# A change to a kernel

A Trainium2 kernel in raw Bass. Each change is traced through the code before it is run; then its result is given, and at the end why.

## The inputs

From the reference program:

~~~python
D_MODEL = 1024
BATCH = 1
SEQ = 256
DEPTH = 1
DEC_BATCH = 1
DEC_SEQ = 1024
PAST_LEN = 256
GRID_W = 64
N_HEADS = 8
HEAD_DIM = 64
V_DIM = 2 * HEAD_DIM
ATTN_WIDTH = N_HEADS * V_DIM
D_HYENA = D_MODEL // 2
HYENA_ORDER = 2
FILTER_EMB = 33
FILTER_HIDDEN = 64
D_FF = 4 * D_MODEL
ROPE_THETA = 10000.0
EPS = 1e-6
Q_BLOCK = 128
DECAY_TARGET = 1e-2
FAST_DECAY_PCT = 0.3
SLOW_DECAY_PCT = 1.5
Q_COLS = N_HEADS * 2 * HEAD_DIM
K_COLS = N_HEADS * 2 * HEAD_DIM
V_COLS = N_HEADS * V_DIM
HY_COLS = 3 * D_HYENA
GATE_COLS = 2 * D_MODEL
IN_COLS = Q_COLS + K_COLS + V_COLS + HY_COLS + GATE_COLS
SPLITS = (Q_COLS, Q_COLS + K_COLS, Q_COLS + K_COLS + V_COLS, Q_COLS + K_COLS + V_COLS + HY_COLS)
kernel_name = "diff_hyena_prefix_dit_step"
~~~

The reference program's inputs, by name, type and shape:

~~~text
x_prompt: float32 [1, 256, 1024]
x_sample: float32 [1, 1024, 1024]
cache_k: float32 [1, 1, 256, 8, 2, 64]
cache_v: float32 [1, 1, 256, 8, 128]
c: float32 [1, 1024]
c_ctx: float32 [1024]
w_ada: float32 [1, 1024, 6144]
b_ada: float32 [1, 6144]
norm1_g: float32 [1, 1024]
norm2_g: float32 [1, 1024]
w_in: float32 [1, 1024, 6656]
lam_q1: float32 [1, 64]
lam_k1: float32 [1, 64]
lam_q2: float32 [1, 64]
lam_k2: float32 [1, 64]
attn_subln_g: float32 [1, 128]
conv_w: float32 [1, 3, 1536]
conv_b: float32 [1, 1536]
filt_w1: float32 [1, 33, 64]
filt_b1: float32 [1, 64]
filt_w2: float32 [1, 64, 64]
filt_b2: float32 [1, 64]
filt_w3: float32 [1, 64, 2048]
filt_freq: float32 [1, 64]
hy_bias: float32 [1, 2, 512]
w_br_attn: float32 [1, 1024, 1024]
w_br_hy: float32 [1, 512, 1024]
w_out: float32 [1, 1024, 1024]
w_up: float32 [1, 1024, 4096]
w_down: float32 [1, 4096, 1024]
final_g: float32 [1024]
~~~

## The kernel

This version passes the check below. Parts that the changes do not touch are left out, as marked.

~~~python
from contextlib import ExitStack, contextmanager
import math
import numpy as np
import concourse.bass as bass
from concourse import mybir
F32 = mybir.dt.float32
F32R = mybir.dt.float32r
ALU = mybir.AluOpType
ACT = mybir.ActivationFunctionType
AX = mybir.AxisListType
P = 128
D = 1024
KD = D // P
CTX, LAT, PAST = 256, 1024, 256
T = CTX + LAT
TT = T // P
SEGS = [(0, CTX), (CTX, LAT)]
CHUNKS = [(0, 256), (256, 512), (768, 512)]
NC = len(CHUNKS)
BANKS = 2 * NC
# ... lines 21 to 33 left out
class Room:
# ... lines 35 to 42 left out
    def over(self, name, offset, shape, dt=F32):
        return self.nc.alloc_sbuf_tensor_at(f"{self.name}_{name}", shape, dt, offset=offset)
    def sem(self, name):
        self.sems.append(self.nc.alloc_semaphore(name=f"{self.name}_{name}"))
        return self.sems[-1]
# ... lines 48 to 59 left out
def products(pe, out, w_hi, w_lo, x_hi, x_lo, first, last, loose=False):
    pe.matmul(out, w_hi, x_hi, start=first, stop=False, skip_group_check=loose)
    pe.matmul(out, w_hi, x_lo, start=False, stop=False, skip_group_check=loose)
    return pe.matmul(out, w_lo, x_hi, start=False, stop=last, skip_group_check=loose)
def tiles(c):
    at, m = CHUNKS[c]
# ... lines 66 to 69 left out
CTX_Q, LAT_Q = CTX // P, LAT // P
UNITS = CTX_Q + LAT_Q
KEYS = CTX + PAST + LAT
KEY_LAT = CTX + PAST
# ... lines 74 to 80 stand in the diff
    LOAD_LATE = {0: 2, 5: 1, 6: 2, 7: 1, 8: 1, 10: 2, 11: 1, 12: 1, 15: 1, 16: 1, 17: 1}
    assert sum(ADA_AT) + sum(ADA_LATE.values()) == WITH_ADA == sum(ADA_AT) + sum(LOAD_LATE.values())
    V_ORDER = [(n, t) for n in range(NB) for group in value_groups(n) for t in group]
    QK_O = N_QK * NC
    AHEAD = 2
    with stage(nc, "hd") as st:
        st.clears = True
        first_at = st.place()
        raw = [st.sb(f"raw{s}", [P, KD, P]) for s in range(2)]
        assert st.place() == ahead_at[0]
        st.sb("ahead0", [P, 2 * KD * P])
        assert st.place() == ahead_at[1]
# ... lines 93 to 95 left out
        w_hi, w_lo = (ahead + [later[f"w{x}{s}"] for s in (2, 3)] for x, ahead in (("hi", ahead_hi), ("lo", ahead_lo)))
# ... lines 97 to 107 left out
        next_at = first_weights_at(first_at)
        size = 4 * KD * P
        assert qk_at <= next_at and next_at + 6 * size <= free_to
        next_raw = [st.over(f"nextraw{j}", next_at + j * size, [P, KD, P]) for j in range(2)]
# ... lines 112 to 117 stand in the diff
        (hi_done, lo_done, out_mm, quarter, evac, tables_in, cache_in, new_k_out, prep, rotated, part_h, part_l,
         part_out, cond_in, sigm, silu, ada_dot, fin) = (st.sem(n) for n in (
            "hi_done", "lo_done", "out_mm", "quarter", "evac", "tables_in", "cache_in", "new_k_out", "prep", "rotated",
            "part_h", "part_l", "part_out", "cond_in", "sigm", "silu", "ada_dot", "fin"))
# ... lines 122 to 129 left out
        def _(sp):
# ... lines 131 to 153 left out
            for n in range(N_QK):
# ... lines 155 to 159 left out
                sp.wait_ge(evac, (n + 1) * NC)
# ... lines 161 to 197 left out
        def _(act):
            def weights(j):
                act.wait_ge(raw_in[j % 2], 16 * ((j - AHEAD) // 2 + 1))
                if QUARTERS <= j < N_QK + QUARTERS:
                    act.wait_ge(out_mm, NC * (j - QUARTERS + 1))
# ... lines 203 to 206 left out
                act.activation(w_hi[j % QUARTERS][:], raw[j % 2][:], ACT.Copy).then_inc(hi_done, 1)
# ... lines 208 to 217 left out
            for n in range(N_QK):
# ... lines 219 to 224 left out
                for c, (at, m) in enumerate(CHUNKS):
                    to = at + PAST if n % 2 and c else at
                    act.wait_ge(out_mm, n * NC + c + 1)
                    act.activation(qk[n % 2][:, to:to + m], bank[(n * NC + c) % 8][:, 0:m], ACT.Copy
# ... lines 229 to 238 left out
        def _(pool):
            def weights(j):
                pool.wait_ge(hi_done, j + 1 - AHEAD)
                pool.tensor_tensor(w_lo[j % QUARTERS][:], raw[j % 2][:], w_hi[j % QUARTERS][:], ALU.subtract
                                   ).then_inc(lo_done, 1)
            def rotate(n):
# ... lines 245 to 252 left out
                pool.tensor_tensor(qk[s][:, at], qk[s][:, at], swp[s][:], ALU.add).then_inc(rotated, 1)
# ... lines 254 to 267 left out
        def _(pe):
            for n in range(N_QK):
                s = n % QUARTERS
                if n >= AHEAD:
                    pe.wait_ge(lo_done, n + 1 - AHEAD)
                for c, (at, m) in enumerate(CHUNKS):
                    o = n * NC + c
# ... lines 275 to 280 stand in the diff
            wv_hi, wv_lo = ([w[s][:].rearrange("p (k x) c -> p k (x c)", k=2) for s in range(QUARTERS)]
                            for w in (w_hi, w_lo))
            o = QK_O
            for n in range(NB):
                for group in value_groups(n):
                    pe.wait_ge(evac, o + len(group) - 8)
                    for kq in range(QUARTERS):
                        if group[0] == 0:
                            pe.wait_ge(lo_done, N_QK + n * QUARTERS + kq + 1 - AHEAD)
                        for x, t in enumerate(group):
                            tok = slice(t * P, (t + 1) * P)
                            for kk in range(2):
                                k = 2 * kq + kk
                                mm = products(pe, bank[(o + x) % 8][:], h_hi[:, k, tok], h_lo[:, k, tok],
# ... lines 295 to 301 left out
        def _(dve):
            def lower(n):
                dve.wait_ge(part_h, n + 1)
                dve.tensor_tensor(part_lo[:, 0:width(n)], qk[n % 2][:], part_hi[:, 0:width(n)], ALU.subtract
                                  ).then_inc(part_l, 1)
            def modulation(n):
                dve.wait_ge(wa_in[n % 2], 16 * (n // 2 + 1))
                for seg in range(2):
                    if n or seg:
                        dve.wait_ge(ada_dot, 2 * n + seg)
# ... lines 312 to 317 stand in the diff
            for n in range(N_QK):
                if n >= 2:
                    lower(n - 2)
                for x in range(sum(ADA_AT[:n]), sum(ADA_AT[:n + 1])):
                    modulation(x)
            for n in (N_QK - 2, N_QK - 1):
                lower(n)
# ... lines 325 to 333 left out
            for s in range(2):
                m = dve.tensor_tensor(g.mod[:, FIRST_ADA:ADA_U, s], mod2[:, :, s], g.bada[:, FIRST_ADA:ADA_U],
                                      ALU.add)
# ... lines 337 to 354 left out
def stage_attention(nc, g, h_hi, h_lo, w_hi, w_lo, l0_all, ss_all):
    N = U_U + G_U
    OUTS = N * NC
    FIRST_OUTS = NC
# ... lines 359 to 367 left out
    for part, to in enumerate((slice(CTX, CTX + FOURTH), slice(CTX + 2 * FOURTH - 1, CTX + FOURTH - 1, -1),
                               slice(CTX + 3 * FOURTH, CTX + 4 * FOURTH),
                               slice(CTX + 3 * FOURTH - 1, CTX + 2 * FOURTH - 1, -1))):
# ... lines 371 to 373 left out
    with stage(nc, "at") as st:
# ... lines 375 to 382 left out
        st.sb("first", [P, 4 * KD * P])
# ... lines 384 to 396 left out
        raw_in, qk_in, v_in, gate_out, o_stored, qk, maxed, exped = ([st.sem(f"{n}{s}") for s in range(2)] for n in (
            "raw_in", "qk_in", "v_in", "gate_out", "o_stored", "qk", "maxed", "exped"))
        (hi_done, lo_done, out_mm, evac, cw_in, cleared, middle, left, convolved, conv_out, small, combined, turned,
         moved, pv, o_out, o_squared, hy_v_in) = (st.sem(n) for n in (
# ... lines 401 to 409 left out
        def _(sp):
# ... lines 411 to 425 left out
            for u in range(STEPS):
# ... lines 427 to 430 left out
                if n is not None and n >= U_U:
                    sp.wait_ge(evac, NC * (n + 1))
# ... lines 433 to 456 left out
        def _(pool):
# ... lines 458 to 464 left out
            def weights(j):
                pool.wait_ge(hi_done, j + 1 - AHEAD)
                pool.tensor_tensor(w_lo[j % 2][:], raw[j % 2][:], w_hi[j % 2][:], ALU.subtract).then_inc(lo_done, 1)
# ... lines 468 to 477 left out
        def _(pe):
            def projection():
                for n in range(N):
                    if n >= AHEAD:
                        pe.wait_ge(lo_done, n + 1 - AHEAD)
                    for c, (at, m) in enumerate(THIRDS):
                        if n or c:
                            pe.wait_ge(evac, n * NC + c)
# ... lines 486 to 551 left out
        def _(act):
            def weights(j):
                act.wait_ge(raw_in[j % 2], 16 * ((j - AHEAD) // 2 + 1))
                if j >= 2:
                    act.wait_ge(out_mm, NC * (j - 1))
                act.activation(w_hi[j % 2][:], raw[j % 2][:], ACT.Copy).then_inc(hi_done, 1)
# ... lines 558 to 572 left out
            def weigh_middle(n):
# ... lines 574 to 577 left out
                act.wait_ge(evac, NC * (n + 1))
# ... lines 579 to 625 left out
        def _(dve):
# ... lines 627 to 633 left out
            def combine(u):
# ... lines 635 to 644 left out
                dve.scalar_tensor_tensor(out=a[:, 0:nk], in0=e[1][:, 0:nk], scalar=coef[:], in1=e[0][:, 0:nk],
                                         op0=ALU.mult, op1=ALU.add).then_inc(combined, 1)
            def weigh_left(n):
                dve.wait_ge(middle, n + 1)
                for col, to, m in PIECES[n]:
                    ins = dve.scalar_tensor_tensor(out=conv[:, to], in0=pad[n % 2][:, col - 1:col - 1 + m],
                                                   scalar=cw[:, n, 0:1], in1=conv[:, to], op0=ALU.mult, op1=ALU.add)
                ins.then_inc(left, 1)
            def weigh_right(n):
                dve.wait_ge(left, n + 1)
                for col, to, m in PIECES[n]:
                    ins = dve.scalar_tensor_tensor(out=conv[:, to], in0=pad[n % 2][:, col + 1:col + 1 + m],
                                                   scalar=cw[:, n, 2:3], in1=conv[:, to], op0=ALU.mult, op1=ALU.add)
# ... lines 658 to 684 left out
LAT_FT, CTX_FT = LAT // P, CTX // P
FTILES = LAT_FT + CTX_FT
HALF_T = [LAT // 2 // P, CTX // 2 // P]
# ... lines 688 to 707 left out
    return (ctx + [(LAT_FT, 2)] + [(j, c) for j in odd for c in range(2)] + [(1, 2)]
            + [(j, c) for j in even for c in range(2)])
def filter_runs():
    out = []
# ... lines 712 to 717 stand in the diff
ADA_N = 256
ADA_K = 4
ADA_BLOCKS = FIRST_ADA * P // ADA_N
# ... lines 721 to 723 left out
def stage_head(nc, g, h_hi, h_lo, h_at):
# ... lines 725 to 744 left out
    with stage(nc, "fd") as st:
# ... lines 746 to 755 left out
        at = h_at
# ... lines 757 to 771 left out
        assert at + 2 * HT * half <= h_at + 2 * KD * row
        x_row = [st.over(f"xrow{k}", h_at + (KD + k) * row, [P, T]) for k in range(KD)]
# ... lines 774 to 777 left out
        at = x_at + 4 * NL * CH
# ... lines 779 to 791 left out
        mod_bank = st.bank("mod")
# ... lines 793 to 796 left out
        (net_in, cond_in, w3_in, late_in, decay_c, decay_l, cleared, made_const, sig, done, lam_mm, lam_e, fb_done, net_mm,
         net_pre, net_y, net_h, w3_sum, w3_h, w3_l, f_h, f_l) = (st.sem(x) for x in (
            "net_in", "cond_in", "w3_in", "late_in", "decay_c", "decay_l", "cleared", "made_const", "sig", "done", "lam_mm",
            "lam_e", "fb_done", "net_mm", "net_pre", "net_y", "net_h", "w3_sum", "w3_h", "w3_l", "f_h", "f_l"))
        (taps, mixed, made, split_hi, spec_mm, scaled, crossed, step_done, ada_mm, ada_row, ada_turn, mod_done, a_done,
         nothing) = (st.sem(x) for x in (
            "taps", "mixed", "made", "split_hi", "spec_mm", "scaled", "crossed", "step_done", "ada_mm", "ada_row",
            "ada_turn", "mod_done", "a_done", "nothing"))
        (squared, token_sums, var_done, std_done, rstd_done, spread, r_done, xa_done, shifted, h_h, h_l) = (
            st.sem(x) for x in ("squared", "token_sums", "var_done", "std_done", "rstd_done", "spread", "r_done", "xa_done",
                                "shifted", "h_h", "h_l"))
        low0 = [st.sem(f"low0_{p}") for p in range(PAIRS)]
        low1_ctx, low1_odd, low1_even = (st.sem(f"low1_{n}") for n in ("ctx", "odd", "even"))
        stream_in = [st.sem(f"stream_in{s}") for s in range(STREAM)]
        ada_in = [st.sem(f"ada_in{s}") for s in range(2)]
        row_in = [st.sem(f"row_in{k}") for k in range(KD)]
        tab_in = [st.sem(f"tab_in{s}") for s in range(TAB_SLOTS)]
        stored = [st.sem(f"stored{s}") for s in range(OB)]
        w_in, w_split, w_low = st.sem("w_in"), st.sem("w_split"), st.sem("w_low")
        bias_in = st.sem("bias_in")
        slot = H * half
        w_raw = [st.over(f"wraw{j}", x_at + (NL + H) * half + 4 * KD * P * j, [P, KD, P]) for j in range(2)]
        w_at = [x_at + slot, x_at + 2 * slot]
        w_hi, w_lo = ([st.over(f"w{x}{j}", w_at[j] + i * 4 * KD * P, [P, KD, P], F32R) for j in range(2)]
# ... lines 821 to 830 left out
        def home(o, p):
            return eo[PAIR_HOME[PAIR_ORDER.index((o, p))]]
# ... lines 833 to 856 left out
        def unit_end(m):
            return m // M * R + RUN_AT[m % M + 1]
# ... lines 859 to 896 left out
        def _(sp):
# ... lines 898 to 954 left out
            for u in range(CTX_UNITS, M):
# ... lines 956 to 960 left out
                if u >= ROWS_FROM and u != ODD_UNITS:
                    sp.wait_ge(made, len(PAIR_ORDER))
                    k = 2 * (u - ROWS_FROM - (u > ODD_UNITS))
                    for k in range(k, min(k + 2, KD)):
                        sp.dma_start(x_row[k][:], g.d["xT"][k]).then_inc(row_in[k], 16)
# ... lines 966 to 974 left out
        def _(pool):
            def load_table(m):
                used = slice(0, len(operands(m % M)))
# ... lines 978 to 985 stand in the diff
                pool.wait_ge(split_hi, i + 1)
                pool.tensor_tensor(lo_of(x), src, hi_of(x), ALU.subtract).then_inc(low, 1)
            def first_lows(p):
                for i in range(FIRST_AT[p], FIRST_AT[p + 1]):
                    lower(i, low0[p])
# ... lines 991 to 1002 left out
            for u in range(CTX_UNITS, M):
                next_table(u)
                if u == CTX_UNITS + 1:
                    for i in range(CTX_AT, ODD_AT):
                        lower(i, low1_ctx)
                if ODD_UNITS <= u < ODD_UNITS + 4:
                    at = ODD_AT + 2 * (u - ODD_UNITS)
                    for i in range(at, at + 2):
                        lower(i, low1_odd)
            for u in range(M):
                next_table(M + u)
                for i in range(EVEN_AT + 2 * u, min(EVEN_AT + 2 * u + 2, len(SPLITS))):
                    lower(i, low1_even)
                if u >= ODD_UNITS and u - ODD_UNITS < len(POOL_LOWS):
                    k = POOL_LOWS[u - ODD_UNITS]
                    pool.wait_ge(h_h, k + 1)
                    pool.tensor_tensor(h_lo[:, k], x_row[k][:], h_hi[:, k], ALU.subtract).then_inc(h_l, 1)
            for j in range(2):
                pool.wait_ge(w_split, j + 1)
                pool.tensor_tensor(w_lo[j][:], w_raw[j][:], w_hi[j][:], ALU.subtract).then_inc(w_low, 1)
# ... lines 1023 to 1025 left out
        def _(pe):
# ... lines 1027 to 1077 left out
            def unit(m):
# ... lines 1079 to 1092 left out
                for i, part in enumerate(parts):
# ... lines 1094 to 1098 left out
                    mm.then_inc(spec_mm, 1)
# ... lines 1100 to 1167 left out
        def _(act):
# ... lines 1169 to 1189 left out
            def first_split(p):
                act.wait_ge(made, PAIR_ORDER.index((0, p)) + 1)
# ... lines 1192 to 1196 left out
            def scale(x):
                act.wait_ge(spec_mm, x + 1)
# ... lines 1199 to 1204 left out
            def odd_split(p):
                act.wait_ge(made, PAIR_ORDER.index((1, p)) + 1)
# ... lines 1207 to 1209 left out
            def shift(k):
# ... lines 1211 to 1219 left out
                act.wait_ge(shifted, POOL_LOWS.index(k) + 1)
                act.activation(h_hi[:, k], dst[:], ACT.Copy).then_inc(h_h, 1)
# ... lines 1222 to 1275 left out
            act.wait_ge(made, PAIR_ORDER.index((1, 0)) + 1)
# ... lines 1277 to 1283 left out
            act.wait_ge(spec_mm, ODD_DONE)
# ... lines 1285 to 1296 left out
            act.wait_ge(spec_mm, R)
# ... lines 1298 to 1301 left out
            for u in range(CTX_UNITS, M):
# ... lines 1303 to 1309 left out
                if u == M - 3:
                    act.wait_ge(w_in, 32)
                    for j in range(2):
                        act.activation(w_hi[j][:], w_raw[j][:], ACT.Copy).then_inc(w_split, 1)
        @block.vector
        def _(dve):
# ... lines 1316 to 1325 left out
            def sine_argument(n, i):
# ... lines 1327 to 1329 left out
                step(dve.tensor_scalar(n_[:, cols], y[:, cols], 1 / (2 * math.pi), ROUND, ALU.mult, ALU.add))
                step(dve.tensor_scalar(n_[:, cols], n_[:, cols], -ROUND, None, ALU.add))
                step(dve.scalar_tensor_tensor(out=y[:, cols], in0=n_[:, cols], scalar=-TWO_PI_HI, in1=y[:, cols],
                                              op0=ALU.mult, op1=ALU.add))
                step(dve.scalar_tensor_tensor(out=y[:, cols], in0=n_[:, cols], scalar=-TWO_PI_LO, in1=y[:, cols],
                                              op0=ALU.mult, op1=ALU.add))
                dve.tensor_scalar(y[:, cols], y[:, cols], PI_F, -PI_F, ALU.min, ALU.max).then_inc(net_y, 1)
            def w3_sums(o):
                dve.tensor_tensor(w3[0:HID, o], w3_raw[0:HID, 0, o], w3_raw[0:HID, 1, o], ALU.add)
# ... lines 1339 to 1343 left out
            def pair(s):
# ... lines 1345 to 1359 left out
                if lat:
# ... lines 1361 to 1368 left out
                    for i in range(2):
                        dve.tensor_tensor(out[:, 2 * i], t[:, 2 * i], t[:, 2 * i + 1], ALU.add)
# ... lines 1371 to 1383 left out
            def modulations():
                for s in range(2):
                    ins = dve.tensor_tensor(g.mod[:, 0:FIRST_ADA, s], pm[:, :, s], g.bada[:, 0:FIRST_ADA], ALU.add)
# ... lines 1387 to 1389 left out
                for s in range(2):
                    ins = dve.scalar_tensor_tensor(out=a[:, :, s], in0=g.mod[:, KD:2 * KD, s], scalar=1.0, in1=g.n1[:],
                                                   op0=ALU.add, op1=ALU.mult)
                ins.then_inc(a_done, 1)
            def cross(m):
# ... lines 1395 to 1397 left out
                dve.wait_ge(spec_mm, x + 1)
# ... lines 1399 to 1402 left out
                dve.scalar_tensor_tensor(out=ob[x % OB][:], in0=bank_of(x)[:], scalar=wf[:, w:w + 1], in1=high[:],
                                         op0=ALU.mult, op1=ALU.add)
                w, op = (w, ALU.subtract) if c == 0 else (FTILES + w, ALU.add)
                dve.scalar_tensor_tensor(out=high[:], in0=bank_of(x)[:], scalar=wf[:, w:w + 1], in1=high[:],
                                         op0=ALU.mult, op1=op).then_inc(crossed, 1)
            def multiply(k):
                dve.wait_ge(row_in[k], 16)
                for s, (at, m) in enumerate(SEGS):
                    x = x_row[k][:, at:at + m]
                    ins = dve.scalar_tensor_tensor(out=x, in0=x, scalar=a[:, k, s:s + 1], in1=acc[:, at:at + m],
                                                   op0=ALU.mult, op1=ALU.mult)
# ... lines 1414 to 1420 stand in the diff
                ins.then_inc(h_l, 1)
            dve.wait_ge(net_in, 64)
            dve.tensor_scalar(fb[:], vec[:, 0:2], vec[:, 2:3], None, ALU.mult).then_inc(fb_done, 1)
            dve.wait_ge(sig, 1)
# ... lines 1425 to 1429 left out
            const(dve.tensor_reduce(lam_s[:], lam_p[:], AX.X, ALU.add))
# ... lines 1431 to 1436 left out
            const(dve.scalar_tensor_tensor(out=g.neg_lam[:], in0=lam_x[:, 1:2], scalar=-LAM_INIT, in1=lam_x[:, 0:1],
                                           op0=ALU.add, op1=ALU.subtract))
# ... lines 1439 to 1457 left out
            dve.tensor_scalar(r[:], p_sum, 1.0 / D, EPS, ALU.mult, ALU.add).then_inc(var_done, 1)
# ... lines 1459 to 1482 left out
            cross(M + ODD_UNITS + 1)
            lower(0)
            cross(M + ODD_UNITS + 2)
# ... lines 1486 to 1495 stand in the diff
    else:
        at = mirror * (CTX // 2) + (tile - HALF_T[0]) * P
    return slice(at, at + P)
def folded_columns(mirror, tile):
    if tile >= HALF_T[0]:
        at = (tile - HALF_T[0]) * P
# ... lines 1502 to 1505 left out
    first = LAT // 2 - 1 - tile // 2 * P if tile % 2 else tile // 2 * P
    if mirror:
        first = LAT - 1 - first
    first += CTX
    return slice(first, first + P) if tile % 2 == mirror else slice(first, first - P, -1)
# ... lines 1511 to 1543 left out
def stage_hyena(nc, g, z, v_at):
    JOBS = [(mirror, tile) for tile in range(HT) for mirror in range(2)]
    LAT_JOBS = 2 * HALF_T[0]
    with stage(nc, "hy") as st:
# ... lines 1548 to 1569 left out
        (runs, folded, fold_hi, fold_lo, fwd_read, g_ready, g_hi, g_lo, p_copied, even_read, butterflied, odd_low, q_read,
         zdone, v_turned, z_moved, x1_in, x1_turned, early_in, gs_low) = (st.sem(x) for x in names)
        tab_in = [st.sem(f"tab_in{s}") for s in range(TAB_SLOTS)]
        spec_in = [st.sem(f"spec_in{s}") for s in range(2)]
# ... lines 1574 to 1606 left out
        def _(pe):
# ... lines 1608 to 1639 left out
            def forward(o, x, c, tiles, last):
# ... lines 1641 to 1644 left out
                first = 0 if j < LAT_FT else HALF_T[0]
# ... lines 1646 to 1674 left out
            def inverse(o, i, x):
# ... lines 1676 to 1692 left out
                for out, g_tiles, first, last in n_runs:
                    for tile in g_tiles:
                        if i == 0 or i == HALF_T[0]:
                            pe.wait_ge(gs_low if half else g_lo, o * FTILES + F_ORDER.index(tile) + 1)
# ... lines 1697 to 1821 left out
        def _(dve):
            def fold(n):
# ... lines 1824 to 1830 left out
                dve.tensor_tensor(scr[n % 2][:, 0], z[0][:, i], z[1][:, i], ALU.add)
# ... lines 1832 to 1840 left out
            def even_sums(o, pair):
# ... lines 1842 to 1847 left out
                for k, read in enumerate((a_c, b_s)):
                    dve.wait_ge(p_copied, 5 * o + 2 * pair + k + 1)
                    dve.tensor_tensor(sums[2 * k], read[:], p_sb[k][:], ALU.add)
# ... lines 1851 to 1853 left out
            def odd_tile(o, i):
                n = o * HT + i
                b_p, b_q = (bank[b] for b in ODD_BANKS[o][i])
                if i == HALF_T[0]:
                    dve.wait_ge(runs, (o + 1) * RUNS)
                    dve.wait_ge(p_copied, 5 * o + 5)
                    dve.tensor_tensor(z[0][:, i], p_sb[0][:], b_q[:], ALU.add)
# ... lines 1861 to 1864 left out
                dve.tensor_tensor(z[0][:, i], b_p[:], sums[i % 2], ALU.add)
                dve.tensor_tensor(q, b_q[:], sums[2 + i % 2], ALU.add).then_inc(q_read, 1)
                dve.wait_ge(q_read, n + 1)
                dve.tensor_tensor(z[1][:, i], z[0][:, i], q, ALU.subtract)
                dve.tensor_tensor(z[0][:, i], z[0][:, i], q, ALU.add).then_inc(butterflied, 1)
# ... lines 1870 to 1878 left out
            for o in range(2):
                for x in range(FTILES):
# ... lines 1881 to 1898 left out
                    dve.tensor_tensor(w[:, 2], w[:, 2], w[:, 3], ALU.add).then_inc(g_ready, 1)
# ... lines 1900 to 1925 left out
def stage_merge(nc, g, z, z_at, l0_all, ss_all, early_at, x2, o_first):
# ... lines 1927 to 1934 left out
    WIDE_TO = (FROM + NC) * G
    FILL = [("h", c) for c in range(NC)] + [("a", k) for k in range(HEADS)]
    with stage(nc, "mg") as st:
        st.clears = True
# ... lines 1939 to 1950 left out
        raw, w_hi, w_lo = (w_raw0, w_raw1), (w_hi0, w_hi1), (w_lo0, w_lo1)
        gate = [st.over(f"gate{s}", first_at + s * 8 * T, [P, 2, T]) for s in range(2)]
        m_at = [z_at + 4 * T * k for k in range(4)] + [oh_at, raw0_at, x2_at, first_at]
        m_row = [st.over(f"m{k}", at, [P, T]) for k, at in enumerate(m_at)]
# ... lines 1955 to 1960 left out
        bank = [[st.bank(f"{x}{c}") for c in range(NC)] for x in "ah"]
        turn_bank = [st.bank(f"t{i}") for i in range(2)]
        oh_bank = bank[0] + bank[1][:1]
        wide = turn_bank + bank[0]
# ... lines 1965 to 1970 stand in the diff
        oh_turned, oh_gated, oh_h, oh_l, small, stdd, scaled_act, scaled_dve, o_turned, o_h, o_l = (
            st.sem(x) for x in ("oh_turned", "oh_gated", "oh_h", "oh_l", "small", "stdd", "scaled_act", "scaled_dve",
                                "o_turned", "o_h", "o_l"))
        block = st.block()
# ... lines 1975 to 1981 left out
        def _(sp):
            def load_w(n, s):
                sp.dma_start(raw[s][:], g.d["w_br"][n]).then_inc(raw_in[s], 16)
            def load_gates(n, s):
                for h in range(2):
                    sp.dma_start(gate[s][:, h], g.gatesT[h * KD + n]).then_inc(gate_in[s], 16)
# ... lines 1988 to 1999 left out
            for n in range(KD):
# ... lines 2001 to 2004 left out
                if n + 2 < KD:
                    sp.wait_ge(summed, NC * (n + 1))
                    load_gates(n + 2, s)
            sp.wait_ge(mm, NC * (KD - 1))
            sp.dma_start(next_raw[:], g.d["w_tail"][0]).then_inc(next_in, 16)
        @block.scalar
        def _(act):
            def weights(n):
                s = n % 2
                act.wait_ge(raw_in[s], 16 * (n // 2 + 1))
                if n >= 2:
                    act.wait_ge(mm, NC * (n - 1))
                act.activation(w_hi[s][:], raw[s][:], ACT.Copy).then_inc(hi_done, 1)
            def gates(n):
                s = n % 2
                act.wait_ge(gate_in[s], 32 * (n // 2 + 1))
                act.activation(gate[s][:], gate[s][:], ACT.Sigmoid).then_inc(sig, 1)
# ... lines 2022 to 2061 left out
        def _(pool):
            def weights(n):
                pool.wait_ge(hi_done, n + 1)
                pool.tensor_tensor(w_lo[n % 2][:], raw[n % 2][:], w_hi[n % 2][:], ALU.subtract).then_inc(lo_done, 1)
            weights(0)
            weights(1)
            for n in range(KD):
                for c, (at, m) in enumerate(CHUNKS):
                    pool.wait_ge(gated, n * NC + c + 1)
# ... lines 2071 to 2087 stand in the diff
                for i, (r, n) in enumerate(GROUP_OF):
                    q = h * G + i
                    if r < BY_ACT or h < ALL_ACT:
                        pe.wait_ge(scaled_act, h + 1)
# ... lines 2092 to 2101 left out
            def part(n, k, c):
                s = n % 2
                at, m = CHUNKS[c]
                return products(pe, bank[k < CHT][c][:, 0:m], w_hi[s][:, k], w_lo[s][:, k], o_hi[:, k, at:at + m],
                                o_lo[:, k, at:at + m], k in (0, CHT), k in (CHT - 1, K - 1))
            def fill(kind, x):
# ... lines 2108 to 2112 left out
                for c in range(NC):
# ... lines 2114 to 2131 left out
            for n in range(1, KD):
                pe.wait_ge(lo_done, n + 1)
                for c in range(NC):
                    pe.wait_ge(gated, (n - 1) * NC + c + 1)
# ... lines 2136 to 2139 left out
        def _(dve):
# ... lines 2141 to 2151 left out
            def lower(h):
                for i, (r, n) in enumerate(GROUP_OF):
                    q = h * G + i
                    cols = slice(r * P, (r + n) * P)
                    dve.wait_ge(o_h, q + 1)
                    dve.scalar_tensor_tensor(out=o_lo[:, CHT + h, cols], in0=turn_at[q][:, 0:n * P],
                                             scalar=g.subln[:], in1=o_hi[:, CHT + h, cols], op0=ALU.mult,
                                             op1=ALU.subtract).then_inc(o_l, 1)
            dve.tensor_tensor(e2[:], l0_all[:], l0_all[:], ALU.mult).then_inc(small, 1)
            dve.wait_ge(small, 1)
            dve.scalar_tensor_tensor(out=var[:], in0=e2[:], scalar=EPS * VD, in1=ss_all[:], op0=ALU.mult, op1=ALU.add
# ... lines 2163 to 2178 left out
            for h in range(HEADS):
                if ALL_ACT <= h + 1 < HEADS:
                    scale_units(h + 1)
                lower(h)
            for n in range(KD):
                dve.wait_ge(sig, n + 1)
                for c, (at, m) in enumerate(CHUNKS):
                    dve.wait_ge(mm, n * NC + c + 1)
                    for h in range(2):
# ... lines 2188 to 2193 stand in the diff
QUAD_SEG = [1, 0, 1, 1]
NQ = len(QUADS)
MID = T // 2
PARTS_OF = [(0, 2), (1, 3)]
OUT_BANKS = 5
GEMM_BANKS = 4
W_SLOTS = 4
GT = 4
GROUPS = FF // P // GT
PAIRS_UP = FF // P // 2
# ... lines 2204 to 2209 left out
def up_products():
    begun = [(0, i, g) for i in (1, 2) for g in range(2)]
    first = [(0, i, 0) for i in (5, 6, 3, 7, 4)]
# ... lines 2213 to 2219 left out
    return begun + first + early + second + rest[:-len(last)] + last, parts + rest
def down_jobs():
    jobs = []
    for i in range(GROUPS):
# ... lines 2224 to 2226 left out
        else:
            jobs += [(GT * i + n // 2, n, c) for n in range(KD) for c in range(NC)]
    return jobs
def stage_tail(nc, g, from_at, m_row, rows_to, next_at, next_raw, next_hi, next_lo):
    OUTS, DOWNS = out_jobs(), down_jobs()
    UPS, EMPTIED = up_products()
    N_OUT = 3 * KD
# ... lines 2234 to 2236 left out
    FIRST_LAST = len(DOWNS) - NC * KD
# ... lines 2238 to 2245 left out
    with stage(nc, "tl") as st:
# ... lines 2247 to 2251 left out
        w_at = second_at + KD * row
        slot = 8 * KD * P
        assert rows_to == x_at and next_at == w_at + slot + 3 * slot // 2
        st.sb("space", [P, (w_at + 5 * slot - base) // 4])
# ... lines 2256 to 2281 left out
        raw = [st.over(f"raw{s}", w_at + s * 4 * KD * P, [P, KD, P]) for s in range(2)]
        slot_at = [w_at + slot * (1 + s) for s in range(W_SLOTS)]
        w_hi, w_lo = ([st.over(f"w{x}{s}", slot_at[s] + i * 4 * KD * P, [P, KD, P], F32R) for s in range(W_SLOTS)]
# ... lines 2285 to 2310 left out
        raw_in = [st.sem(f"raw_in{s}") for s in range(2)]
        x_in, hi_done, lo_done, m_h, m_l, mm, added, sq_done, summed, sums, var_done, std_done, rstd_done, diag_done = (
            st.sem(x) for x in ("x_in", "hi_done", "lo_done", "m_h", "m_l", "mm", "added", "sq_done", "summed", "sums",
                                "var_done", "std_done", "rstd_done", "diag_done"))
        spread, xm_done, shifted, first_h, first_l, t_made, late_h, a_done = (st.sem(x) for x in (
            "spread", "xm_done", "shifted", "first_h", "first_l", "t_made", "late_h", "a_done"))
        sq_read = st.sem("sq_read")
        x1_out = [st.sem(f"x1_out{s}") for s in range(3)]
        low = {n: st.sem(f"low_{n}") for n in ("b22", "t1", "t2", "t3", "t4")}
        gh_done, gl_done, sums_made, up_mm, copied, rectified, mixed, made, squared = (st.sem(x) for x in (
            "gh_done", "gl_done", "sums_made", "up_mm", "copied", "rectified", "mixed", "made", "squared"))
        u_stored = [[st.sem(f"u_stored{r}{p}") for p in range(2)] for r in range(2)]
        row_in = [st.sem(f"row_in{k}") for k in range(KD)]
        u_in = [[st.sem(f"u_in{s}{k}") for k in range(GT)] for s in range(2)]
        u_h, u_l, u_l2, down_mm, f_added, scaled, stored = (
            st.sem(x) for x in ("u_h", "u_l", "u_l2", "down_mm", "f_added", "scaled", "stored"))
# ... lines 2327 to 2333 left out
        def weight_slot(j):
            if j < 2:
                return (next_hi, next_lo) if j == 0 else (w_hi1, w_lo1)
            return w_hi[j % W_SLOTS], w_lo[j % W_SLOTS]
# ... lines 2338 to 2359 left out
        def _(sp):
# ... lines 2361 to 2370 left out
            def keep(n, cols, sem):
                sp.dma_start(g.x1[n, :, cols], x1[:, n, cols]).then_inc(sem, 16)
# ... lines 2373 to 2430 left out
            first = N_OUT + 2 * PAIRS_UP
# ... lines 2432 to 2441 left out
            sp.wait_ge(stored, 16 * NC * KD)
        @block.scalar
        def _(act):
# ... lines 2445 to 2459 left out
            def down_weights(j):
# ... lines 2461 to 2469 left out
                act.activation(w_hi[j % W_SLOTS][:], raw[j % 2][:], ACT.Copy).then_inc(hi_done, 1)
# ... lines 2471 to 2487 left out
            def square(q):
# ... lines 2489 to 2494 left out
                elif q >= 2:
                    act.wait_ge(summed, q - 1)
# ... lines 2497 to 2501 left out
            def shift(c, k):
                act.wait_ge(xm_done, c * KD + k + 1)
                act.activation(x1[:, k, quad(c)], x1[:, k, quad(c)], ACT.Identity,
                               bias=g.mod[:, SHIFT2 + k, QUAD_SEG[c]:QUAD_SEG[c] + 1]).then_inc(shifted, 1)
# ... lines 2506 to 2510 left out
            def late_upper(name, p):
# ... lines 2512 to 2516 left out
                else:
                    act.wait_ge(t_made, 4 * p + ("t1", "t2", "t3", "t4").index(name) + 1)
# ... lines 2519 to 2561 left out
            def final_square(y, n, cols):
                act.wait_ge(f_added, FIRST_LAST + y + 1)
                if y >= 2:
                    act.wait_ge(summed, SUMS + y - 1)
# ... lines 2566 to 2569 left out
            for k in range(KD):
                for c in (0, 1):
                    act.activation(m_hi[c][:, k], m_row[k][:, quad(c)], ACT.Copy).then_inc(m_h, 1)
                if k == 2:
                    out_weights(1)
            for i, k in enumerate(M_LATE):
                for c in (2, 3):
                    act.activation(m_hi[c][:, k], m_row[k][:, quad(c)], ACT.Copy).then_inc(m_h, 1)
# ... lines 2578 to 2719 left out
        def _(pe):
# ... lines 2721 to 2728 left out
            def token_sums(norm, q, after, at):
                pe.wait_ge(summed, after)
# ... lines 2731 to 2852 left out
        def _(dve):
            def out_add(x):
# ... lines 2855 to 2857 left out
                dve.scalar_tensor_tensor(out=x1[:, n, quad(c)], in0=bank[x % OUT_BANKS][:, 0:QUADS[c][1]],
                                         scalar=g.mod[:, GATE1 + n, s:s + 1], in1=x1[:, n, quad(c)],
                                         op0=ALU.mult, op1=ALU.add).then_inc(added, 1)
            def sum_up(q):
# ... lines 2862 to 2864 left out
                if q in (0, KD, 2 * KD):
                    dve.tensor_copy(acc[:, cols], src).then_inc(summed, 1)
                else:
                    dve.wait_ge(summed, q)
                    dve.tensor_tensor(acc[:, cols], acc[:, cols], src, ALU.add).then_inc(summed, 1)
            def scale_of(q, at):
# ... lines 2871 to 2873 left out
                dve.tensor_scalar(var[:, norm, at], src[:, at], 1.0 / D, EPS, ALU.mult, ALU.add).then_inc(var_done, 1)
# ... lines 2875 to 2909 left out
            def late_lower(name, p):
# ... lines 2911 to 2913 left out
                dve.wait_ge(late_h, 5 * p + ("b22", "t1", "t2", "t3", "t4").index(name) + 1)
                dve.tensor_tensor(lo, src, hi, ALU.subtract).then_inc(low[name], 1)
            def weight_sums(q):
# ... lines 2917 to 2927 left out
                dve.tensor_tensor(s1, a21, a22, ALU.add).then_inc(sums_made, 1)
# ... lines 2929 to 2938 left out
            def empty(job):
# ... lines 2940 to 2949 left out
                dve.tensor_tensor(out, up_bank[i][p][:, 0:w], tmp[:, r, quad(p)], ALU.add).then_inc(mixed, 1)
# ... lines 2951 to 2966 left out
            def down_add(x):
# ... lines 2968 to 2972 left out
                else:
                    dve.wait_ge(f_added, x - NC * KD + 1)
                dve.scalar_tensor_tensor(out=x2[n][:, columns(c)], in0=down_bank[x % GEMM_BANKS][:, 0:m],
                                         scalar=g.mod[:, GATE2 + n, s:s + 1], in1=x2[n][:, columns(c)],
                                         op0=ALU.mult, op1=ALU.add).then_inc(f_added, 1)
            def final_sum(y, cols, first):
                dve.wait_ge(sq_done, SQ1 + y + 1)
                if first:
                    dve.tensor_copy(facc[:, cols], fsq[:, y % 2, cols]).then_inc(summed, 1)
                else:
                    dve.wait_ge(summed, SUMS + y)
                    dve.tensor_tensor(facc[:, cols], facc[:, cols], fsq[:, y % 2, cols], ALU.add).then_inc(summed, 1)
# ... lines 2985 to 2993 left out
            for s in range(2):
                ins = dve.scalar_tensor_tensor(out=a[:, :, s], in0=g.mod[:, SCALE2:SCALE2 + KD, s], scalar=1.0,
                                               in1=g.n2[:], op0=ALU.add, op1=ALU.mult)
            ins.then_inc(a_done, 1)
            for k in range(KD):
                for c in (0, 1):
                    dve.wait_ge(m_h, 2 * k + c + 1)
                    dve.tensor_tensor(m_lo[c][:, k], m_row[k][:, quad(c)], m_hi[c][:, k], ALU.subtract).then_inc(m_l, 1)
            dve.wait_ge(a_done, 1)
            for i, k in enumerate(M_LATE):
                for c in (2, 3):
                    dve.wait_ge(m_h, 2 * KD + 2 * i + c - 1)
                    dve.tensor_tensor(m_lo[c][:, k], m_row[k][:, quad(c)], m_hi[c][:, k], ALU.subtract).then_inc(m_l, 1)
# ... lines 3007 to 3090 left out
            for x in range(len(DOWNS)):
                j, n, c = DOWNS[x]
                if x < FIRST_LAST:
                    if x % (NC * KD) == (2 if x >= NC * KD else 15) and j // GT + 1 < GROUPS:
# ... lines 3095 to 3108 left out
            final_sum(NC * KD - 1, columns(C_ORDER[-1]), False)
            scale_of(NQ + NC - 1, tiles(C_ORDER[-1]))
            for k in range(KD):
                finish(NC - 1, k)
def build(nc, d, scratch="Internal"):
# ... lines 3114 to 3128 left out
    with stage(nc, "all") as st:
# ... lines 3130 to 3134 left out
        g.mod = st.sb("mod", [P, ADA_U, 2])
        g.subln, g.neg_lam = st.sb("subln", [P, 1]), st.sb("neglam", [P, 1])
        l0_all, ss_all = (st.sb(n, [P, HEADS * UNITS]) for n in ("l0", "ss"))
        with stage(nc, "h") as hs:
            h_at = hs.place()
            h_hi = hs.sb("hi", [P, KD, T], F32R)
            h_lo = hs.sb("lo", [P, KD, T], F32R)
            ahead = stage_head(nc, g, h_hi, h_lo, h_at)
            first = stage_heads(nc, g, h_hi, h_lo, *ahead)
            v_at = stage_attention(nc, g, h_hi, h_lo, *first, l0_all, ss_all)
        with stage(nc, "z") as zs:
            z_at = zs.place()
            z = [zs.sb(n, [P, HT, CH]) for n in ("F", "M")]
            early = stage_hyena(nc, g, z, v_at)
            handed = stage_merge(nc, g, z, z_at, l0_all, ss_all, *early)
        stage_tail(nc, g, z_at, *handed)
# ... lines 3151 to 3306 left out
~~~

## The check

Each version is built for the chip and then run in the instruction-level simulator with its race detector on. The run must end, and the outputs must be finite and agree with the reference within bounds. A version can fail by a data race, a semaphore race, a deadlock, NaN or inf, wrong values, a read of memory that it has not written, or a refusal by the build. The simulator fills memory that was never written with NaN and refuses most reads of bytes that still belong to an earlier tile.

## Change 1, to the kernel above

~~~diff
--- before.py
+++ after.py
@@ -74,7 +74,7 @@
 def value_groups(n):
     singles = range(4, 6) if n == 0 else range(4, TT)
     return [(0, 1, 2, 3)] + [(t,) for t in singles] + ([(6, 7, 8, 9)] if n == 0 else [])
-def stage_heads(nc, g, h_hi, h_lo, ahead_at, ahead_hi, ahead_lo):
+def stage_heads(nc, g, h_hi, h_lo, x_row, ahead_at, ahead_hi, ahead_lo):
     WITH_ADA = ADA_U - FIRST_ADA
     ADA_AT = [2] * 2 + [1] * (N_QK - 2)
     ADA_LATE = {4: 1, 5: 1, 6: 3, 10: 4, 14: 1, 15: 1, 16: 1, 17: 1, 18: 1}
@@ -112,6 +112,7 @@
         next_hi, next_lo = ([st.over(f"next{x}{j}", next_at + (2 + 2 * i + j) * size, [P, KD, P], F32R)
                              for j in range(2)] for i, x in enumerate(("hi", "lo")))
         next_in, next_split, next_low = st.sem("next_in"), st.sem("next_split"), st.sem("next_low")
+        late_low = st.sem("late_low")
         bank = [st.bank(f"b{i}") for i in range(8)]
         raw_in, wa_in, swp_in = ([st.sem(f"{x}{s}") for s in range(2)] for x in ("raw_in", "wa_in", "swp_in"))
         v_stored = [st.sem(f"vstored{s}") for s in range(4)]
@@ -275,6 +276,8 @@
                     if o >= 8:
                         pe.wait_ge(evac, o - 7)
                     for k in range(KD):
+                        if n == 0 and c == 1 and k in LATE_LOWS:
+                            pe.wait_ge(late_low, LATE_LOWS.index(k) + 1)
                         mm = products(pe, bank[o % 8][:, 0:m], w_hi[s][:, k], w_lo[s][:, k], h_hi[:, k, at:at + m],
                                       h_lo[:, k, at:at + m], k == 0, k == KD - 1)
                     mm.then_inc(out_mm, 1)
@@ -312,6 +315,9 @@
                     dve.scalar_tensor_tensor(out=prod[:, seg], in0=wa[n % 2][:], scalar=1.0, in1=cond[:, seg],
                                              op0=ALU.mult, op1=ALU.mult, accum_out=mod2[:, n, seg:seg + 1]
                                              ).then_inc(ada_dot, 1)
+            for k in LATE_LOWS:
+                dve.scalar_tensor_tensor(out=h_lo[:, k, CTX:T], in0=x_row[k][:, CTX:T], scalar=g.mod[:, k, 1:2],
+                                         in1=h_hi[:, k, CTX:T], op0=ALU.add, op1=ALU.subtract).then_inc(late_low, 1)
             dve.wait_ge(sigm, 1)
             dve.tensor_tensor(cond[:], cond[:], prod[:], ALU.mult).then_inc(silu, 1)
             dve.wait_ge(silu, 1)
@@ -712,6 +718,7 @@
     for u, (j, c) in enumerate(filter_units()):
         out += [(u, "only")] if j >= LAT_FT or c == 2 else [(u, "odd"), (u, "even")]
     return out
+LATE_LOWS = (2, 4, 6, 7)
 STREAM = 3
 STRIPS = 4
 SUM_N = T // STRIPS
@@ -978,8 +985,8 @@
                 pool.dma_start(tab[m % TAB_SLOTS][:, :, used], g.d["filt_tab"][m % M][:, :, used]
                                ).then_inc(tab_in[m % TAB_SLOTS], 16)
             def next_table(u):
-                pool.wait_ge(spec_mm, unit_end(u))
                 if u + TAB_SLOTS < 2 * M:
+                    pool.wait_ge(spec_mm, unit_end(u))
                     load_table(u + TAB_SLOTS)
             def lower(i, low):
                 src, x = SPLITS[i]
@@ -1414,7 +1421,7 @@
                 ins.then_inc(xa_done, 1)
             def lower(k):
                 dve.wait_ge(h_h, k + 1)
-                for s, (at, m) in enumerate(SEGS):
+                for s, (at, m) in enumerate(SEGS[:1] if k in LATE_LOWS else SEGS):
                     ins = dve.scalar_tensor_tensor(out=h_lo[:, k, at:at + m], in0=x_row[k][:, at:at + m],
                                                    scalar=g.mod[:, k, s:s + 1], in1=h_hi[:, k, at:at + m], op0=ALU.add,
                                                    op1=ALU.subtract)
@@ -1486,10 +1493,10 @@
             lower(2)
             cross(M + ODD_UNITS + 3)
             lower(4)
+            lower(6)
             cross(M + ODD_UNITS + 4)
-            lower(6)
             lower(7)
-    return w_at, w_hi, w_lo
+    return x_row, w_at, w_hi, w_lo
 def stored_columns(mirror, tile):
     if tile < HALF_T[0]:
         at = CTX + mirror * (LAT // 2) + tile % 2 * FOURTH + tile // 2 * P
@@ -1965,6 +1972,7 @@
         turn_at = [wide[q % len(wide)] if q < WIDE_TO else turn_bank[q % 2] for q in range(HEADS * G)]
         raw_in, gate_in = ([st.sem(f"{n}{s}") for s in range(2)] for n in ("raw_in", "gate_in"))
         next_in, next_split, next_low = st.sem("next_in"), st.sem("next_split"), st.sem("next_low")
+        last_sum = st.sem("last_sum")
         o_in = [st.sem(f"o_in{h}") for h in range(ON_Z, HEADS)]
         hi_done, lo_done, sig, mm, gated, summed = (
             st.sem(x) for x in ("hi_done", "lo_done", "sig", "mm", "gated", "summed"))
@@ -2071,17 +2079,16 @@
                     gt = gate[n % 2]
                     if c == 0 and n in (KD - 3, KD - 2):
                         pool.wait_ge(lo_done, n + 2)
-                    elif c == 0 and n == KD - 1:
-                        pool.wait_ge(summed, NC * n)
-                    pool.tensor_tensor(m_row[n][:, at:at + m], gt[:, 0, at:at + m], gt[:, 1, at:at + m], ALU.add
-                                       ).then_inc(summed, 1)
+                    if n < KD - 1:
+                        pool.tensor_tensor(m_row[n][:, at:at + m], gt[:, 0, at:at + m], gt[:, 1, at:at + m], ALU.add
+                                           ).then_inc(summed, 1)
                     if (n, c) == (KD - 1, 1):
                         pool.wait_ge(next_split, 1)
                         pool.tensor_tensor(next_lo[:], next_raw[:], next_hi[:], ALU.subtract).then_inc(next_low, 1)
                 if n + 2 < KD:
                     weights(n + 2)
             pool.wait_ge(next_low, 1)
-            pool.wait_ge(summed, NC * KD)
+            pool.wait_ge(summed, NC * (KD - 1))
         @block.tensor
         def _(pe):
             def heads(h):
@@ -2188,6 +2195,14 @@
                         part = gate[n % 2][:, h, at:at + m]
                         a = dve.tensor_tensor(part, part, bank[h][c][:, 0:m], ALU.mult)
                     a.then_inc(gated, 1)
+                    if n == KD - 1:
+                        if c == 0:
+                            dve.wait_ge(summed, NC * n)
+                        dve.wait_ge(gated, n * NC + c + 1)
+                        gt = gate[n % 2]
+                        dve.tensor_tensor(m_row[n][:, at:at + m], gt[:, 0, at:at + m], gt[:, 1, at:at + m], ALU.add
+                                          ).then_inc(last_sum, 1)
+            dve.wait_ge(last_sum, NC)
     return m_row, first_at + 4 * T, next_at, next_raw, next_hi, next_lo
 C_ORDER = (1, 2, 0)
 QUADS = [(256, 384), (0, 256), (896, 384), (640, 256)]
~~~

### Trace

1. The hunks in order.
   - `stage_heads` takes `x_row` as a new parameter before `ahead_at`.
   - Stage "hd" gets the semaphore `late_low`.
   - Its PE waits on `late_low` at n == 0, c == 1, for k in `LATE_LOWS`.
   - Its DVE runs four `scalar_tensor_tensor` into `h_lo[:, k, CTX:T]`.
   - `LATE_LOWS = (2, 4, 6, 7)` is a module constant.
   - In "fd", the Pool `next_table` waits on `spec_mm` only when it loads.
   - The DVE `lower(k)` covers only `SEGS[:1]` for late k, `lower(6)` moves ahead of the cross of `M + ODD_UNITS + 4`, and `x_row` is returned.
   - In "mg", `last_sum` is new. The n = 7 sums move from Pool to DVE, and the final Pool wait drops to `NC * (KD - 1)`.

2. Arguments. `ahead = stage_head(...)` is now `(x_row, w_at, w_hi, w_lo)`, and the call `stage_heads(nc, g, h_hi, h_lo, *ahead)` fills `x_row, ahead_at, ahead_hi, ahead_lo` in that order. `LATE_LOWS` is read only inside function bodies, after the module has defined it. Names and arity agree.

3. Do the bytes of `x_row` survive into "hd"? `x_row` k is placed at `h_at + (KD + k) * row` with shape `[P, T]`, so row is 4T = 5120 bytes. `h_hi` fills `h_at` to `h_at + 8 * row`, and `h_lo` follows, so `h_lo[:, k]` has exactly the bytes of `x_row[k]`. The region belongs to the enclosing stage "h", and "hd" takes its space elsewhere. For k = 2, "fd" now overwrites columns 0 to 255 only; columns 256 to 1279 keep the scaled x that `multiply(2)` wrote. The late read finds defined data.

4. Is the late value the same? The old `lower` at s = 1 used `at, m = 256, 1024` and `g.mod[:, k, 1:2]`, with add and then subtract. The new instruction uses CTX:T = 256:1280 and the same scalar. In "hd", DVE writes `g.mod[:, FIRST_ADA:ADA_U, s]`, whose first columns were filled in "fd" as `0:FIRST_ADA`. `multiply` uses `g.mod[:, KD:2 * KD]` for its scale, so column k < 8 is the shift and lies below `FIRST_ADA`. The operation is exactly in place, element on element. Two tensor inputs rule out the 2-port modes, so the split-half overlap hazard that the Trainium skill describes for VectorE in 2×_2P does not arise. Both inputs start at partition 0, so no quadrant rule applies. Operands are legal and values match.

5. Could the chosen k include one that Pool handles? Pool forms `x_row - h_hi` for `POOL_LOWS` after ACT has shifted in place. DVE calls `lower` for 0, 2, 4, 6, 7 in the printed tail, and 2, 4, 6, 7 are all among them. A second shift is not added to any row for which ACT had already added it, as far as the printed lines show.

6. Who reads the late columns, and when? PE at n = 0, c = 0 reads columns 0:256, done in "fd". At c = 1 the range is 256:768, and k = 2, 4, 6, 7 wait for 1, 2, 3, 4. DVE increments in that order from one FIFO queue. At c = 2 the range is 768:1280; PE has already passed the wait for 4, and each instruction wrote the whole of 256:1280. Later n and the value groups follow on the same PE queue. The late instructions wait for nothing, so no cycle with `evac` or `out_mm` arises. The final value 4 is waited on by PE.

7. Inside "fd", `lower` still ends in one `then_inc(h_l, 1)` per k, since `SEGS[:1]` has one element and `ins` is bound. The count of `h_l` stays 8. `h_hi[:, k]`, read later by DVE, was awaited through `h_h` before `lower(k)`.

8. Can the moved `lower(6)` deadlock? It waits for `h_h` ≥ 7. `multiply(6)` must come earlier on DVE, because the printed tail has no multiply. ACT could be stuck only if its `h_hi[:, 6]` came after something needing the cross of `M + ODD_UNITS + 4`. That is the last cross, of the last unit, and it needs the PE result of that unit rather than the reverse. ACT's per-unit lines are left out. A scale waits for `spec_mm`, and PE's last unit would need that cross only if its own banks were reused within the unit. Nothing printed shows that; some doubt remains.

9. Dropped Pool waits on `spec_mm`. The guard removes them for the last `TAB_SLOTS` units of pass two. What followed them?
   - The even lows run at 2 per u from u = 0, early in pass two, where the wait remains.
   - The `POOL_LOWS` work waits for `h_h` and writes the bytes its own input `x_row[k]` occupies. Those bytes were refilled by a load behind `made`, so `spec_mm` is not what frees them.
   - The last work is `w_lo[j]`, at `w_at[j] + 4096`, in filter operand slots.

10. Is `w_lo[j]` still ordered after the matmuls that read those slots? `half` is 4 * CH. With CH = 512 and H = 4, slot = 8192 bytes, so `w_hi[j]` takes the first 4096 and `w_lo[j]` the second. Pool waits for `w_split` ≥ j + 1. ACT increments that at u == M - 3, after writing `w_hi[j]` in the same slot. ACT's scale calls, each behind `act.wait_ge(spec_mm, x + 1)`, stand before it. A slot holds H halves, seemingly one operand group, so whatever freed the `w_hi` half carries over to `w_lo` through `w_split`. The exact operand map is left out. This is the loosest link, yet `w_hi` had the same exposure without Pool's wait.

11. Merge, last sums. `m_row[7]` is at `first_at`, which is also `gate[0][:, 0]`, while n = 7 uses `gate[1]`. Writing it needs the n = 6 sums finished. Pool increments `summed` for n = 0..6, 21 in all, and DVE waits at c = 0 for `NC * n` = 21. This closes c = 1 and c = 2 too. Pool makes those 21 increments without needing `gated` beyond 21, which DVE has given before c = 0 of n = 7. No deadlock.

12. Read-after-write on DVE. The Trainium skill warns that the DRAIN does not make a same-engine read safe. The new lines have `dve.wait_ge(gated, n * NC + c + 1)`, that is 22, 23, 24, on the increment of the h = 1 product; the h = 0 product completes before it on the FIFO. The read of both gate halves is covered.

13. Remaining waits on `summed`. SP asks at most for `NC * (n + 1)` with n ≤ 5, which is 18. Pool's last is 21, the new total. ACT's middle lines are left out; before the change Pool waited for `next_split` ahead of its 24th increment, so ACT could not have needed 24 before that split. The final `dve.wait_ge(last_sum, NC)` matches three increments.

14. Pool at n = 7 still waits for `gated` for each c, then for `next_split` at c = 1, and writes `next_lo`. The removed `summed` wait of 21 concerned the reuse of `first_at`, which Pool no longer writes. Its n = 5 and n = 6 waits on `lo_done` (7 and 8) are kept.

15. Weighing. No fault was found. The riskiest new access is the DVE read of `x_row[k][:, CTX:T]` in "hd" with PE's later read of `h_lo`; `pe.wait_ge(late_low, LATE_LOWS.index(k) + 1)` closes it. The dropped `spec_mm` wait before `w_lo` and the moved `lower(6)` rest partly on unseen lines. The version is expected to pass.

Verdict before the run: it passes the check (chance of passing: 82 in 100).

### Result

The version passed the check. It also gave the right result on a Trainium2 chip.

## Why change 1 passed

A near version read memory that it had not written, or went out of bounds:

~~~text
RuntimeError: Attempt to read data for sbuf tensor hd_xrow2_1743 (id: 120) accessed memory that's potentially conflicting with
  - fd_xrow2_66 (line 44, 
~~~

From that version to this one:

~~~diff
--- before.py
+++ after.py
@@ -75,5 +75,5 @@
     singles = range(4, 6) if n == 0 else range(4, TT)
     return [(0, 1, 2, 3)] + [(t,) for t in singles] + ([(6, 7, 8, 9)] if n == 0 else [])
-def stage_heads(nc, g, h_hi, h_lo, h_at, ahead_at, ahead_hi, ahead_lo):
+def stage_heads(nc, g, h_hi, h_lo, x_row, ahead_at, ahead_hi, ahead_lo):
     WITH_ADA = ADA_U - FIRST_ADA
     ADA_AT = [2] * 2 + [1] * (N_QK - 2)
@@ -113,5 +113,4 @@
                              for j in range(2)] for i, x in enumerate(("hi", "lo")))
         next_in, next_split, next_low = st.sem("next_in"), st.sem("next_split"), st.sem("next_low")
-        late_row = {k: st.over(f"xrow{k}", h_at + (KD + k) * 4 * T, [P, T]) for k in LATE_LOWS}
         late_low = st.sem("late_low")
         bank = [st.bank(f"b{i}") for i in range(8)]
@@ -318,5 +317,5 @@
                                              ).then_inc(ada_dot, 1)
             for k in LATE_LOWS:
-                dve.scalar_tensor_tensor(out=h_lo[:, k, CTX:T], in0=late_row[k][:, CTX:T], scalar=g.mod[:, k, 1:2],
+                dve.scalar_tensor_tensor(out=h_lo[:, k, CTX:T], in0=x_row[k][:, CTX:T], scalar=g.mod[:, k, 1:2],
                                          in1=h_hi[:, k, CTX:T], op0=ALU.add, op1=ALU.subtract).then_inc(late_low, 1)
             dve.wait_ge(sigm, 1)
@@ -1498,5 +1497,5 @@
             cross(M + ODD_UNITS + 4)
             lower(7)
-    return w_at, w_hi, w_lo
+    return x_row, w_at, w_hi, w_lo
 def stored_columns(mirror, tile):
     if tile < HALF_T[0]:
@@ -3157,5 +3156,5 @@
             h_lo = hs.sb("lo", [P, KD, T], F32R)
             ahead = stage_head(nc, g, h_hi, h_lo, h_at)
-            first = stage_heads(nc, g, h_hi, h_lo, h_at, *ahead)
+            first = stage_heads(nc, g, h_hi, h_lo, *ahead)
             v_at = stage_attention(nc, g, h_hi, h_lo, *first, l0_all, ss_all)
         with stage(nc, "z") as zs:
~~~

The place most easily broken is the moved read. In stage "hd", DVE now reads rows whose scaled x was written in stage "fd", at the bytes `h_at + (KD + k) * row` that also hold `h_lo[:, k]`. Two things must hold.

First, the bytes must survive. `SEGS[:1] if k in LATE_LOWS else SEGS` makes the early `lower` overwrite only columns 0 to 255 of those rows, so 256 to 1279 keep their data.

Second, the read must go through the tensor that was written. `return x_row, w_at, w_hi, w_lo` and `in0=x_row[k][:, CTX:T]` keep the "fd" handle. The near version instead made `late_row` with `st.over(f"xrow{k}", h_at + (KD + k) * 4 * T, [P, T])`. Its offset is the same, since the row is 4 * 1280 = 5120 bytes, but the tensor is new and nothing writes under that name. The message names that pair: a read of `hd_xrow2` conflicts with `fd_xrow2`. k = 2 is the first entry of `LATE_LOWS`. The ownership rule comes from the stated check and the message.

PE is then held by `pe.wait_ge(late_low, LATE_LOWS.index(k) + 1)` at c = 1, the first chunk with columns past 255.

The trace in hindsight. Step 3 carries most of the forecast: it shows that the bytes and columns survive. It argues from addresses alone. It never asks which handle the checker accepts, though step 2 had traced that `x_row` is passed on. The near version had the same addresses and failed, so step 3's reason is not sufficient by itself. Step 6 closes the order for PE. Steps 8, 9 and 10 rested on left-out lines, and step 10 also guessed CH, H and `half`; the pass shows no deadlock from the moved `lower(6)` and no race reported after the dropped `spec_mm` waits. Step 13 left ACT's lines in the merge open; the run completed.

To carry over. When a read of overlaid bytes moves into a later stage, check both that the bytes survive and that the read uses the handle through which they were written; a fresh tensor at the same offset was refused here.
